# A change to a kernel

A Trainium2 kernel in raw Bass. Each change is traced through the code before it is run; then its result is given, and at the end why.

## The inputs

From the reference program:

~~~python
D_MODEL = 1024
BATCH = 1
SEQ = 512
DEPTH = 2
N_HEADS = 16
N_KV_HEADS = 2
HEAD_DIM = 64
GROUP = N_HEADS // N_KV_HEADS
ROT_DIM = HEAD_DIM // 4
ROPE_THETA = 500000.0
WINDOW = 128
BLOCK = 128
CONV_CH = D_MODEL // 2
CONV_WIDTH = 31
D_FF = -(-(8 * D_MODEL) // (3 * 256)) * 256
EPS = 1e-6
Q_W = N_HEADS * HEAD_DIM
KV_W = N_KV_HEADS * HEAD_DIM
IN_W = Q_W + 2 * KV_W + 2 * CONV_CH + 2 * D_MODEL
SPLITS = tuple(int(s) for s in np.cumsum([Q_W, KV_W, KV_W, CONV_CH, CONV_CH, D_MODEL])[:])
DEPTH_2 = 1
CHUNK = 128
RET_HEADS = 4
RET_DK = 128
RET_DV = 256
RET_QK_W = RET_HEADS * RET_DK
RET_V_W = RET_HEADS * RET_DV
SGU_GROUPS = 4
SGU_W = 1024
SGU_GW = SGU_W // SGU_GROUPS
D_FF_2 = 2816
CONV_W = 3
ROPE_BASE = 10000.0
IN_SPLITS = (RET_QK_W, RET_QK_W, RET_V_W, RET_V_W, SGU_W, SGU_W, D_MODEL, D_MODEL)
IN_W_2 = sum(IN_SPLITS)
_drawn_inputs = setup_inputs
def setup_inputs(seed=0):
    out = dict(first_inputs(seed))
    for name, value in second_inputs(seed + 1).items():
        if name != "x":
            out[name + "_2"] = value
    return out
def setup_inputs(seed=0):
    import zlib
    import numpy as np
    out = dict(_drawn_inputs(seed))
    spreads = {}
    factors = {'norm_mix': 3.009,
     'q_norm': 8.0,
     'k_norm': 8.0,
     'sinks': 18.089,
     'conv_ln_g': 3.41,
     'conv_ln_b': 3.681,
     'sgu_ln_b_2': 20.338,
     'b_spatial_2': 19.359,
     'conv_b_2': 4.06,
     'sgu_ln_g_2': 5.611,
     'g_post_mix_2': 3.79,
     'g_pre_ffn_2': 3.029,
     'g_post_ffn_2': 4.334}
    for name, (base, spread) in spreads.items():
        noise = np.random.default_rng([zlib.crc32(name.encode()), seed]).standard_normal(out[name].shape)
        drawn = base * np.exp(spread * noise) if base else spread * noise
        out[name] = __import__('jax').numpy.asarray(drawn.astype(out[name].dtype))
    for name, factor in factors.items():
        out[name] = (out[name] * factor).astype(out[name].dtype)
    return out
~~~

## The kernel

This version passes the check below. Parts that the changes do not touch are left out, as marked.

~~~python
from contextlib import ExitStack, contextmanager
import concourse.bass as bass
from concourse import mybir
import numpy as np
ALU = mybir.AluOpType
ACT = mybir.ActivationFunctionType
F32 = mybir.dt.float32
F32R = mybir.dt.float32r
P = 128
D = 1024
T = 512
KT = D // P
TB = T // P
DEPTH = 2
HEADS, KV_HEADS, HD = 16, 2, 64
QT = HEADS * HD // P
CONV_CH, TAPS = 512, 31
CT = CONV_CH // P
PADW = T + TAPS - 1
FF = 2816
FT = FF // P
EPS = 1e-6
ROT = HD // 4
RH, DK, DV = 4, 128, 256
SGU_G = 4
DWIN = T + (TB - 1) * P
CH = 2048
HALF = FT // 2 * P
TAPS_U, TAPS_KV = (8, 8, 8, 8), 6
TAPS_ATT = (6, 5) + (QT - 2) * (4,) + (14, 6)
VT = CT - 1
assert sum(TAPS_U) + TAPS_KV + sum(TAPS_ATT) == VT * TAPS
TABLES_DURING = {0: (1, 2), 1: (3,)}
LN_EXP = "natural_log_exp_and_others"
L_UG, L_KV, L_QG, L_GB, L_CO, L_OUT, L_GU, L_DOWN = 4, 2, 8, 4, 2, 4, 22, 16
L_CHUNKS = L_UG + L_KV + L_QG + L_GB + L_CO + L_OUT + L_GU + L_DOWN
S_SV, S_U, S_SGU, S_RET, S_AR, S_RO, S_OUT, S_UP, S_DOWN = 4, 4, 8, 12, 4, 4, 4, 22, 16
L_MM = 102
S_CHUNKS = S_SV + S_U + S_SGU + S_RET + S_AR + S_RO + S_OUT + S_UP + S_DOWN
N_CHUNKS = DEPTH * L_CHUNKS + S_CHUNKS
C_ID, C_ONE, C_BD, C_ROT1, C_SEL, C_ROT2, C_MASK = 0, 128, 256, 384, 512, 768, 896
C_N = 1152
A_QN, A_KN, A_SINK, A_CW, A_CB, A_LG, A_LB, A_GF, A_GN = 0, 1, 2, 18, 142, 146, 150, 154, 162
A_N = 170
B_GP, B_GF, B_GO, B_DL, B_G0, B_CV = 0, 8, 16, 24, 32, 40
B_N = B_CV + 8 * FT
class Loops:
    def __init__(self, eng, name, strides):
        self.eng, self.name, self.strides, self.counts, self.n_loops = eng, name, strides, {}, 0
    def park(self, sem):
        self.eng.sem_inc(sem, 1)
    def count(self, sem):
        if sem.name not in self.counts:
            self.counts[sem.name] = Count(self.eng, sem)
        return self.counts[sem.name]
    @contextmanager
    def loop(self, start, end):
        key = (self.name, self.n_loops)
        self.n_loops += 1
        strides = self.strides.setdefault(key, {})
        with self.eng.Fori(start, end) as i:
            outer = {k: (c.base, c.n) for k, c in self.counts.items()}
            for k, c in self.counts.items():
                if strides.get(k, 0):
                    c.base, c.n = self.eng.snap(c.base + c.n + (i - start) * strides[k]), 0
            before = {k: c.n for k, c in self.counts.items()}
            yield i
            for k, c in self.counts.items():
                strides[k] = c.n - before.get(k, 0)
        for k, c in self.counts.items():
            base, n = outer.get(k, (0, 0))
            c.base, c.n = base, n + (end - start) * strides[k]
class Count:
    def __init__(self, eng, sem):
        self.eng, self.sem, self.base, self.n = eng, sem, 0, 0
    def up(self, by=1):
        self.n += by
        return by
    def skip(self, by=1):
        self.n += by
    def next(self, by=1):
        self.n += by
        return self.base + self.n
    def now(self, back=0):
        return self.base + (self.n - back)
def program(nc, W, X, CONST, PARL, PARS, ROPE1, ROPE2, SGT, DIST, OUT, strides):
    with ExitStack() as ctx:
        def sb(name, shape, dt=F32):
            return ctx.enter_context(nc.sbuf_tensor(name, shape, dt))
        raw = sb("w_raw", [P, 2, CH])
        whi = sb("w_hi", [P, 2, CH], F32R)
        wlo = sb("w_lo", [P, 2, CH], F32R)
# ... lines 93 to 95 left out
        pars = sb("pars", [P, B_N])
        rstd = sb("rstd", [P, T])
        ssum = sb("ssum", [P, T])
# ... lines 99 to 113 left out
        def phase(*tensors):
            made = []
            with ExitStack() as inner:
                for name, shape, dt in tensors:
                    made.append(inner.enter_context(nc.sbuf_tensor(name, shape, dt)))
            return made
        z2, _ = phase(("z2", [P, KT, T], F32), ("z2_pad", [P, KT, T], F32))
        xh = sb("in_hi", [P, KT, T], F32R)
        xl = sb("in_lo", [P, KT, T], F32R)
        acth, actl = phase(("act_hi", [P, FT, T], F32R), ("act_lo", [P, FT, T], F32R))
        (ga, y, apad, qh, ql, kh, kl, vh, vl, pr, pth, ptl, rope1, ems) = phase(
            ("gate_a", [P, KT, T], F32), ("conv_y", [P, CT, T], F32), ("conv_in", [P, CT, PADW], F32),
            ("q_hi", [P, 2, T], F32R), ("q_lo", [P, 2, T], F32R), ("k_hi", [P, 2, T], F32R),
            ("k_lo", [P, 2, T], F32R), ("v_hi", [P, TB, 2, 192], F32R), ("v_lo", [P, TB, 2, 192], F32R),
            ("probs", [P, 2, 4, 256], F32), ("pt_hi", [P, 2, 896], F32R), ("pt_lo", [P, 2, 896], F32R),
            ("rope1", [P, 2, T], F32), ("ems", [P, T], F32))
# ... lines 130 to 154 left out
        def psum(name, shape):
            return ctx.enter_context(nc.psum_tensor(name, shape, F32))
        mm = [psum("mm0", [P, T]), psum("mm1", [P, T])]
        sp = [psum("sp0", [P, 4, 256]), psum("sp1", [P, 4, 256])]
        spf = [t[:, :, :].rearrange("p a b -> p (a b)") for t in sp]
        ob = psum("ob", [P, T])
        mi = psum("misc", [P, T])
        def sem(name):
            return ctx.enter_context(nc.semaphore(name))
        s_x0 = sem("first_tile_loaded")
        s_x1 = sem("x_loaded")
        s_cst = sem("constants_loaded")
        s_par = sem("params_loaded")
        s_tab = sem("sgu_tables_loaded")
        s_tab2 = sem("ret_tables_loaded")
        s_raw = [sem("raw_loaded0"), sem("raw_loaded1")]
        s_whi = sem("w_hi_ready")
        s_w = sem("w_ready")
        s_mm = sem("tile_ready")
        s_half = sem("half_done")
        s_mmf = sem("tile_taken")
# ... lines 176 to 183 left out
        s_sq = sem("square_ready")
        s_sum = sem("square_added")
        s_zs = sem("sum_zeroed")
# ... lines 187 to 195 left out
        s_po = sem("pool_own")
# ... lines 197 to 217 left out
        LEAD = TAPS - 1
        def tile(t, m, lo=0, hi=T):
            if isinstance(m, int):
                return t[:, m, lo:hi]
            return t[:, bass.ds(m, 1), lo:hi].rearrange("p a t -> p (a t)")
        def col(t, c):
            return t[:, c:c + 1] if isinstance(c, int) else t[:, bass.ds(c, 1)]
        def r32(ap):
            return ap.bitcast(F32)
        block = ctx.enter_context(nc.Block())
        @block.sync
        def _(e):
            L = Loops(e, "sp", strides)
            w_free = L.count(s_w)
            def load(n, slot, cols=CH):
                e.wait_ge(s_w, w_free.next())
                e.dma_start(raw[:, slot, 0:cols],
                            W[bass.ds(n, 1), :, 0:cols].rearrange("a p c -> (a p) c")).then_inc(s_raw[slot], 16)
            def stage(n0, pairs, cols=(CH, CH)):
                with L.loop(0, pairs) as i:
                    for c in range(2):
                        load(n0 + i * 2 + c, c, cols[c])
            e.dma_start(x[:, 0:1, :], X[:, 0:1, :]).then_inc(s_x0, 16)
            e.dma_start(pars[:], PARS[:]).then_inc(s_x0, 16)
            load(0, 0)
            e.dma_start(x[:, 1:KT, :], X[:, 1:KT, :]).then_inc(s_x1, 16)
            load(1, 1)
            e.dma_start(cst[:], CONST[:]).then_inc(s_cst, 16)
            with L.loop(0, DEPTH) as l:
                n = e.snap(l * L_CHUNKS)
                e.wait_ge(s_in, l * (2 * KT) + KT)
                e.dma_start(parl[:], PARL[bass.ds(l, 1)].rearrange("a p c -> (a p) c")).then_inc(s_par, 16)
                e.dma_start(rope1[:], ROPE1[:]).then_inc(s_par, 16)
                load(n + 2, 0)
                load(n + 3, 1)
                load(n + L_UG, 0, CH // 2)
                load(n + L_UG + 1, 1, CH // 2)
                stage(n + (L_UG + L_KV), (L_QG + L_GB + L_CO + L_OUT + L_GU) // 2)
                stage(n + (L_CHUNKS - L_DOWN), L_DOWN // 2, (HALF, HALF))
                load(n + L_CHUNKS, 0)
                load(n + (L_CHUNKS + 1), 1)
            n = DEPTH * L_CHUNKS
            e.wait_ge(s_mmf, DEPTH * L_MM + 2)
            sg = SGT[:, 2 * D:].rearrange("p (a g q) -> p a g q", a=2, g=SGU_G)
            for t, src in ((gtab, SGT[:, 0:D]), (btab, SGT[:, D:2 * D]), (bsp, sg[:, 0]), (wspr, sg[:, 1])):
                e.dma_start(t[:], src).then_inc(s_tab, 16)
            stage(n + 2, (S_SV + S_U + S_SGU) // 2 - 1)
            n += S_SV + S_U + S_SGU
            load(n, 0)
            load(n + 1, 1)
            e.wait_ge(s_mmf, DEPTH * L_MM + 16 + 8 + 8 + 16 + 2)
            e.dma_start(rope2[:], ROPE2[:]).then_inc(s_tab2, 16)
# ... lines 270 to 277 left out
        def _(e):
            L = Loops(e, "pool", strides)
# ... lines 280 to 285 left out
            summed.skip(1)
            def add_squares():
                e.wait_ge(s_zs, zeroed.next())
                for k in range(KT):
                    e.wait_ge(s_sq, sq_in.next())
                    if k:
                        e.wait_ge(s_sum, added.now())
                    e.tensor_tensor(ssum[:], ssum[:], sq[:, k % 2, :], ALU.add).then_inc(s_sum, added.up())
            def newton():
                e.wait_ge(s_r2, r2.next())
                e.tensor_tensor(sq[:, 1, :], sq[:, 1, :], tB[:, 0:T], ALU.mult).then_inc(s_po, own.up())
                e.wait_ge(s_po, own.now())
                L.park(s_idle)
                e.tensor_scalar(sq[:, 1, :], sq[:, 1, :], -0.5, 1.5, ALU.mult, ALU.add).then_inc(s_po, own.up())
                e.wait_ge(s_po, own.now())
                e.tensor_tensor(tC[:], tC[:], sq[:, 1, :], ALU.mult).then_inc(s_root, root.up())
            def add_taps(j0, count):
                for j in range(j0, min(j0 + count, TAPS)):
                    e.wait_ge(s_tap, product.next())
                    if j == 0:
                        e.sem_inc(s_acc, summed.up())
                    else:
                        e.wait_ge(s_acc, summed.now())
                        e.tensor_tensor(y[:, VT, :], y[:, VT, :], ssum[:], ALU.add).then_inc(s_acc, summed.up())
            add_squares()
            with L.loop(0, DEPTH) as l:
                e.wait_ge(s_mmf, l * L_MM + 2)
                L.park(s_idle)
                e.memset(apad[:, :, 0:LEAD], 0.0).then_inc(s_zero, zero.up())
                for v in (vh, vl):
                    e.memset(r32(v[:, :, :, 0:64]), 0.0).then_inc(s_zero, zero.up())
                    e.memset(r32(v[:, :, :, 128:192]), 0.0).then_inc(s_zero, zero.up())
                newton()
                for c in range(QT):
# ... lines 320 to 328 left out
        def _(e):
            L = Loops(e, "act", strides)
# ... lines 331 to 339 left out
            taken.skip(2)
            misc_taken.skip(1)
            def prep(slot, cols=CH, after_half=False):
                e.wait_ge(s_raw[slot], raws[slot].next(16))
                if after_half:
                    e.wait_ge(s_half, half.next())
                else:
                    e.wait_ge(s_mm, tiles.now())
                e.activation(whi[:, slot, 0:cols], raw[:, slot, 0:cols], ACT.Copy).then_inc(s_whi, whi_out.up())
            def inverse_root(src, dst, signal=None):
                e.activation(src, src, ACT.Ln).then_inc(s_ao, own.up())
                e.wait_ge(s_ao, own.now())
                told = signal or fn
                e.activation(dst, src, ACT.Exp, scale=-0.5).then_inc(told.sem, told.up())
            def hi(dst, src, scale=1.0):
                e.activation(dst, src, ACT.Copy, scale=scale).then_inc(s_fn, fn.up())
            def square(src, k):
                e.activation(tile(sq, k), src, ACT.Square).then_inc(s_sq, sq_out.up())
            def head_root():
                e.wait_ge(s_msf, misc_taken.next())
                e.activation(sq[:, 1, :], tB[:, 0:T], ACT.Ln).then_inc(s_ao, own.up())
                e.wait_ge(s_ao, own.now())
                e.activation(tC[:], sq[:, 1, :], ACT.Exp, scale=-0.5).then_inc(s_ao, own.up())
                e.wait_ge(s_ao, own.now())
                e.activation(sq[:, 1, :], tC[:], ACT.Square).then_inc(s_r2, r2.up())
            def tap_products(j0, count):
                for j in range(j0, min(j0 + count, TAPS)):
                    w = parl[:, A_CW + VT * TAPS + j:A_CW + VT * TAPS + j + 1]
                    a = apad[:, VT, j:j + T]
                    e.wait_ge(s_acc, summed.now())
                    summed.skip(1)
                    if j == 0:
                        e.activation(y[:, VT, :], a, ACT.Identity, scale=w,
                                     bias=parl[:, A_CB + VT:A_CB + VT + 1]).then_inc(s_tap, product.up())
                    else:
                        e.activation(ssum[:], a, ACT.Copy, scale=w).then_inc(s_tap, product.up())
            e.wait_ge(s_x0, 32)
            prep(0)
            for k in range(KT):
                if k == 1:
                    e.wait_ge(s_x1, 16)
                e.wait_ge(s_sum, added.next())
                hi(xh[:, k, :], x[:, k, :], pars[:, B_G0 + k:B_G0 + k + 1])
                square(x[:, k, :], k % 2)
            prep(1)
            with L.loop(0, DEPTH) as l:
                e.preload_act_table_set(LN_EXP)
                e.wait_ge(s_msf, misc_taken.next())
                e.activation(rstd[:], ems[:], ACT.Ln).then_inc(s_ao, own.up())
                e.wait_ge(s_ao, own.now())
                e.activation(rstd[:], rstd[:], ACT.Exp, scale=-0.5).then_inc(s_fn, fn.up())
                for c in range(L_UG):
                    tiles.skip(2)
# ... lines 393 to 398 left out
                e.activation(sq[:, 1, :], pr[:, 0, 0:2, :].rearrange("p a b -> p (a b)"),
                             ACT.Square).then_inc(s_sqq, sqq.up())
                e.preload_act_table_set(LN_EXP)
                e.wait_ge(s_par, par.next(32))
# ... lines 403 to 406 left out
                for c in range(QT + 2):
                    if c < QT:
                        e.wait_ge(s_mm, tiles.next())
                        e.activation(sq[:, 0, :], mm[0][:], ACT.Square).then_inc(s_sqq, sqq.up())
                        tap_products(4 * c, 1)
                    if c >= 2:
# ... lines 413 to 484 left out
                with L.loop(0, L_OUT // 2) as i:
                    for c in range(2):
                        for d in range(2):
                            m = i * 4 + (2 * c + d)
                            tiles.skip(1)
                            if d:
                                prep(c)
                            e.wait_ge(s_sum, added.next())
                            e.wait_ge(s_mmf, taken.next())
                            hi(tile(xh, m), tile(x, m), col(parl, m + A_GF))
# ... lines 495 to 497 left out
                inverse_root(tD[:], rstd[:])
                def gated(m, c, cols=CH):
                    tiles.skip(2)
                    prep(c, cols)
                    e.wait_ge(s_mmf, taken.next())
                    e.activation(tC[:], tA[:, 0:T], ACT.Silu).then_inc(s_fn, fn.up())
                    taken.skip(1)
                    e.wait_ge(s_val, val.next())
                    hi(tile(acth, m), tD[:])
                with L.loop(0, L_GU // 2 - 1) as i:
                    gated(i * 2, 0)
                    gated(i * 2 + 1, 1)
                gated(FT - 2, 0, HALF)
                gated(FT - 1, 1, HALF)
                def down(m, d, cols=HALF):
                    prep(0, cols, after_half=True)
                    tiles.skip(1)
                    prep(1, cols)
                    e.wait_ge(s_sum, added.next())
                    e.wait_ge(s_mmf, taken.next())
                    hi(tile(xh, m), tile(x, m), col(parl, m + A_GN))
                    square(tile(x, m), d)
                with L.loop(0, KT // 2 - 1) as i:
                    down(i * 2, 0)
                    down(i * 2 + 1, 1)
# ... lines 523 to 569 left out
            def decay_table(hd):
                e.wait_ge(s_val, val.next())
                e.activation(dtab[:, hd, :], dtab[:, hd, :], ACT.Exp).then_inc(s_fn, fn.up())
            decay_table(0)
            def v_hi(b):
                tiles.skip(1)
                e.wait_ge(s_mmf, taken.next())
                hi(rvh[:, b, :], sq[:, b // 2, DV * (b % 2):DV * (b % 2) + DV])
            def head_squares():
                misc_taken.skip(1)
                for d in range(2):
                    e.wait_ge(s_val, val.next())
                    e.activation(sq[:, d, :], (tC, tD)[d][:], ACT.Square).then_inc(s_fn, fn.up())
            def output_root():
                e.preload_act_table_set(LN_EXP)
                e.wait_ge(s_msf, misc_taken.next())
                inverse_root(sq[:, 0, :], sq[:, 1, :])
# ... lines 587 to 657 left out
            def gated_conv(m, c, cols=CH):
                tiles.skip(2)
                taken.skip(2)
                e.wait_ge(s_val, val.next())
                e.activation(tC[:], tC[:], ACT.Gelu_apprx_tanh).then_inc(s_fn, fn.up())
                prep(c, cols)
                e.wait_ge(s_val, val.next())
                hi(tile(acth, m), tD[:])
# ... lines 666 to 670 left out
            def down2(m, d, more=True):
                if more:
                    prep(0, HALF, after_half=True)
                tiles.skip(1)
                if more:
                    prep(1, HALF)
                e.wait_ge(s_sum, added.next())
                e.wait_ge(s_mmf, taken.next())
                square(tile(z2, m), d)
# ... lines 680 to 688 left out
        def _(e):
            L = Loops(e, "dve", strides)
# ... lines 691 to 703 left out
            w_out.skip(2)
            taken.skip(2)
            own.skip(1)
            misc_taken.skip(1)
            tiles.skip(1)
            TT, TS, STT = e.tensor_tensor, e.tensor_scalar, e.scalar_tensor_tensor
            def step(ins):
                ins.then_inc(s_do, own.up())
                e.wait_ge(s_do, own.now())
            def prep(slot, cols=CH):
                e.wait_ge(s_whi, whi_in.next())
                TT(wlo[:, slot, 0:cols], raw[:, slot, 0:cols], r32(whi[:, slot, 0:cols]),
                   ALU.subtract).then_inc(s_w, w_out.up())
            def take(dst, bank, op_in=None):
                e.wait_ge(s_mm, tiles.next())
                TT(dst, mm[bank][:], rstd[:] if op_in is None else op_in, ALU.mult).then_inc(s_mmf, taken.up())
            def mean_square(n, dst):
                e.wait_ge(s_ms, misc.next())
                TS(dst, mi[:], 1.0 / n, EPS, ALU.mult, ALU.add).then_inc(s_msf, misc_taken.up())
            def input_norm(dst, zero=True):
                mean_square(D, dst)
                if zero:
                    e.memset(ssum[:], 0.0).then_inc(s_zs, zs.up())
                e.wait_ge(s_fn, fn.next())
            def lo(dst, src, hi_, out=None):
                e.wait_ge(s_fn, fn.next())
                told = out or sub
                TT(dst, src, r32(hi_), ALU.subtract).then_inc(told.sem, told.up())
            def in_lo(m, g):
                e.wait_ge(s_fn, fn.next())
                STT(tile(xl, m), tile(x, m), g, r32(tile(xh, m)), ALU.mult, ALU.subtract).then_inc(s_in, in_out.up())
            e.memset(ssum[:], 0.0).then_inc(s_zs, zs.up())
            e.wait_ge(s_x0, 32)
            prep(0)
            for k in range(KT):
                in_lo(k, pars[:, B_G0 + k:B_G0 + k + 1])
            prep(1)
            first = TAPS_U[0] + TAPS_U[1]
            taps = [(0, j) for j in range(first)]
            for t in range(VT - 1):
                more = TAPS - first
                taps += [tj for j in range(more) for tj in ((t, first + j), (t + 1, j))]
                first = more
            taps += [(VT - 1, j) for j in range(first, TAPS)]
            assert sorted(taps) == [(t, j) for t in range(VT) for j in range(TAPS)]
            def convolve(count):
                for t, j in taps[at[0]:at[0] + count]:
                    w = parl[:, A_CW + t * TAPS + j:A_CW + t * TAPS + j + 1]
                    a = apad[:, t, j:j + T]
                    if j == 0:
                        TS(y[:, t, :], a, w, parl[:, A_CB + t:A_CB + t + 1], ALU.mult, ALU.add).then_inc(s_do, own.up())
                    else:
                        e.wait_ge(s_do, own.now(own.n - tapped[t]))
                        STT(y[:, t, :], a, w, y[:, t, :], ALU.mult, ALU.add).then_inc(s_do, own.up())
                    tapped[t] = own.n
                at[0] += count
            with L.loop(0, DEPTH) as l:
# ... lines 761 to 895 left out
                for m in range(KT + 1):
                    if m < KT:
# ... lines 898 to 902 left out
                        e.wait_ge(s_mmf, taken.now())
                        TT(merged[m % 2][:, 0:T], branch, ga[:, m, :], ALU.add).then_inc(s_val, val.up())
                    if m:
                        lo(ml[:, m - 1, :], merged[(m - 1) % 2][:, 0:T], mh[:, m - 1, :])
                    if m in (3, KT):
                        prep(m // KT)
                with L.loop(0, L_OUT // 2) as i:
                    for c in range(2):
                        for d in range(2):
                            m = i * 4 + (2 * c + d)
                            e.wait_ge(s_mm, tiles.next())
                            TT(tile(x, m), mm[d][:], tile(x, m), ALU.add).then_inc(s_mmf, taken.up())
                            in_lo(m, col(parl, m + A_GF))
# ... lines 916 to 918 left out
                L.park(s_idle)
                def gated(m, c, cols=CH):
                    take(tA[:, 0:T], 0)
                    take(tB[:, 0:T], 1)
                    prep(c, cols)
                    e.wait_ge(s_fn, fn.next())
                    e.wait_ge(s_mmf, taken.now())
                    TT(tD[:], tC[:], tB[:, 0:T], ALU.mult).then_inc(s_val, val.up())
                    lo(tile(actl, m), tD[:], tile(acth, m))
                with L.loop(0, L_GU // 2 - 1) as i:
                    gated(i * 2, 0)
                    gated(i * 2 + 1, 1)
                gated(FT - 2, 0, HALF)
                gated(FT - 1, 1, HALF)
                def down(m, d, cols=HALF):
                    prep(0, cols)
                    e.wait_ge(s_mm, tiles.next())
                    TT(tile(x, m), mm[d][:], tile(x, m), ALU.add).then_inc(s_mmf, taken.up())
                    in_lo(m, col(parl, m + A_GN))
                    prep(1, cols)
                with L.loop(0, KT // 2 - 1) as i:
                    down(i * 2, 0)
                    down(i * 2 + 1, 1)
                down(KT - 2, 0)
                down(KT - 1, 1, CH)
# ... lines 944 to 961 left out
            TS(rt[:], ob[:, 0:TB], 1.0 / D, EPS, ALU.mult, ALU.add).then_inc(s_of, o_taken.up())
            e.memset(ssum[:], 0.0).then_inc(s_zs, zs.up())
            e.wait_ge(s_fn, fn.next())
            with L.loop(0, S_SV // 2) as i:
# ... lines 966 to 1008 left out
            def decay_table(h):
                step(TS(dtab[:, h, :], dist[:, 0, :], lg[:, h:h + 1], None, ALU.mult))
                STT(dtab[:, h, :], dist[:, 1, :], lg[:, RH + h:RH + h + 1], dtab[:, h, :],
                    ALU.mult, ALU.add).then_inc(s_val, val.up())
                fn.skip(1)
            e.wait_ge(s_tab2, 32)
            decay_table(0)
            def v_take(b):
                e.wait_ge(s_mm, tiles.next())
                vt = sq[:, b // 2, DV * (b % 2):DV * (b % 2) + DV]
                TS(vt, mm[b % 2][:, 0:DV], rt[:, b:b + 1], None, ALU.mult).then_inc(s_mmf, taken.up())
                lo(rvl[:, b, :], vt, rvh[:, b, :])
            def rotate(src, scale, dst_hi, dst_lo):
                STT(tC[:], src[:, 0:T], scale, rope2[:, 0, :], ALU.mult, ALU.mult).then_inc(s_do, own.up())
                e.wait_ge(s_ms, misc.next())
                STT(tD[:], mi[:], scale, rope2[:, 1, :], ALU.mult, ALU.mult).then_inc(s_msf, misc_taken.up())
                e.wait_ge(s_msf, misc_taken.now())
                TT(tC[:], tC[:], tD[:], ALU.add).then_inc(s_val, val.up())
                lo(dst_lo[:], tC[:], dst_hi[:], qo)
            def centre():
                e.wait_ge(s_ms, misc.next())
                TS(sq[:, 1, :], mi[:], 1.0 / DV, None, ALU.mult).then_inc(s_msf, misc_taken.up())
                e.wait_ge(s_msf, misc_taken.now())
                TT(tC[:], tC[:], sq[:, 1, :], ALU.subtract).then_inc(s_val, val.up())
                TT(tD[:], tD[:], sq[:, 1, :], ALU.subtract).then_inc(s_val, val.up())
                e.wait_ge(s_fn, fn.next(2))
                TT(sq[:, 0, :], sq[:, 0, :], sq[:, 1, :], ALU.add).then_inc(s_rot, rot.up())
            def gate_output(hd):
                mean_square(DV, sq[:, 0, :])
                e.wait_ge(s_fn, fn.next())
                for t in (tC, tD):
                    TT(t[:], t[:], sq[:, 1, :], ALU.mult).then_inc(s_do, own.up())
                for d, t in ((0, tC), (1, tD)):
                    e.wait_ge(s_do, own.now(1 - d))
                    m = 2 * hd + d
                    TT(og[:, m, :], t[:], og[:, m, :], ALU.mult).then_inc(s_og, ogs.up())
# ... lines 1045 to 1146 left out
            def down2(m, d, more=True):
                if more:
                    prep(0, HALF)
                e.wait_ge(s_mm, tiles.next())
                e.tensor_copy(tile(z2, m), mm[d][:]).then_inc(s_mmf, taken.up())
                if more:
                    prep(1, HALF)
# ... lines 1154 to 1167 left out
        def _(e):
            L = Loops(e, "pe", strides)
# ... lines 1170 to 1177 left out
            MM = e.matmul
            def mm3(out, ah, al, bh, bl, first, last, **kw):
                MM(out, ah, bh, start=first, stop=False, **kw)
                MM(out, ah, bl, start=False, stop=False, **kw)
                return MM(out, al, bh, start=False, stop=last, **kw)
            def product(bank, slot, at, hi_, lo_, ks, ready=None, first=True, last=True):
                for j, k in enumerate(ks):
                    if ready is not None:
                        e.wait_ge(ready.sem, ready.next())
                    a = slice((at + j) * P, (at + j + 1) * P)
                    ins = mm3(mm[bank][:], whi[:, slot, a], wlo[:, slot, a], hi_[:, k, :], lo_[:, k, :],
                              first and j == 0, last and j == len(ks) - 1)
                return ins
            def out_tile(bank, slot, at, hi_, lo_, n_k, ready=None):
                e.wait_ge(s_mmf, taken.next())
                product(bank, slot, at, hi_, lo_, range(n_k), ready).then_inc(s_mm, tiles.up())
            def small(lhs, rhs, src=None):
                if src is not None:
                    e.wait_ge(src.sem, src.next())
                e.wait_ge(s_msf, misc_taken.next())
                MM(mi[:], lhs, rhs, start=True, stop=True).then_inc(s_ms, misc.up())
            def token_sums():
                e.wait_ge(s_cst, 16)
                e.wait_ge(s_sum, added.next(KT))
                small(ones, ssum[:])
            def pair(hi_, lo_, ready=None, norm=False):
                for c in range(2):
                    e.wait_ge(s_w, w_in.next())
                    for d in range(2):
                        out_tile(d, c, KT * d, hi_, lo_, KT, ready if c == d == 0 else None)
                        if norm and c == d == 0:
                            token_sums()
            def down():
                def two(ready):
                    for d in range(2):
                        e.wait_ge(s_w, w_in.next())
                        e.wait_ge(s_mmf, taken.next())
                        ins = product(d, 0, 0, acth, actl, range(FT // 2), None if d else ready, last=False)
                        ins.then_inc(s_half, half.up())
                        e.wait_ge(s_w, w_in.next())
                        ins = product(d, 1, 0, acth, actl, range(FT // 2, FT), None if d else ready, first=False)
                        ins.then_inc(s_mm, tiles.up())
                two(sub)
                with L.loop(1, KT // 2):
                    two(None)
            def attend(s, h):
                a = slice(64 * h, 64 * h + 64)
                for n in range(TB):
                    k0 = max(n - 1, 0) * P
                    qs = slice(n * P, (n + 1) * P)
                    ks = slice(k0, (n + 1) * P)
                    ins = mm3(sp[h][:, n, (P if n == 0 else 0):256], qh[a, s % 2, qs], ql[a, s % 2, qs],
                              kh[a, s // 4, ks], kl[a, s // 4, ks], True, True)
                ins.then_inc(s_s, scores.up())
            def turn(h):
                e.wait_ge(s_p, probs.next())
                for j in range(TB):
                    ins = e.transpose(spf[h][:, 256 * j:256 * j + P], pr[:, h, j, P:256], ident)
                    if j + 1 < TB:
                        ins = e.transpose(spf[h][:, 256 * j + P:256 * j + 256], pr[:, h, j + 1, 0:P], ident)
                ins.then_inc(s_pt, pt.up())
            def weigh(s):
                e.wait_ge(s_ptl, ptlo.next(2))
                for h in range(2):
                    for j in range(TB):
                        n = 2 * P if j + 1 < TB else P
                        v = slice(64 - 64 * h, 192 - 64 * h)
                        cs = slice(256 * j, 256 * j + n)
                        ins = mm3(ob[:, j * P:j * P + n], vh[:, j, s // 4, v], vl[:, j, s // 4, v],
                                  pth[:, h, cs], ptl[:, h, cs], h == j == 0, h == 1 and j == TB - 1,
                                  skip_group_check=True)
                ins.then_inc(s_o, o_out.up())
            with L.loop(0, DEPTH) as l:
                pair(xh, xl, inp, norm=True)
                with L.loop(1, L_UG // 2):
                    pair(xh, xl)
                e.wait_ge(s_w, w_in.next())
                out_tile(0, 0, 0, xh, xl, KT)
                e.wait_ge(s_w, w_in.next())
                out_tile(1, 1, 0, xh, xl, KT)
                small(bd, sq[:, 1, :], sqq)
                for c in range(QT + 2):
                    e.wait_ge(s_w, w_in.next())
                    out_tile(0, c % 2, 0, xh, xl, KT)
                    if c >= 2:
# ... lines 1263 to 1288 left out
                    if c < QT:
                        e.wait_ge(s_mmf, taken.now(-1))
                        small(rot1, tD[:])
                e.wait_ge(s_w, w_in.next())
                out_tile(0, 0, 0, xh, xl, KT)
                out_tile(1, 0, KT, xh, xl, KT)
                small(ones, tA[:, 0:T], rot)
                e.wait_ge(s_w, w_in.next())
                out_tile(0, 1, 0, xh, xl, KT)
                small(ones, tA[:, 0:T], rot)
                out_tile(1, 1, KT, xh, xl, KT)
                for m in range(KT):
                    if m % 4 == 0:
                        e.wait_ge(s_w, w_in.next())
                    out_tile(m % 2, m // 4, CT * (m % 4), cvh, cvl, CT, None if m else sub)
                pair(mh, ml, sub)
# ... lines 1305 to 1309 left out
                down()
            def token_major(slot, bank, b, ready=None):
                e.wait_ge(s_mmf, taken.next())
                ts = slice(b * P, (b + 1) * P)
                for k in range(KT):
                    if ready is not None:
                        e.wait_ge(ready.sem, ready.next())
                    ws = slice(256 * k, 256 * k + 256)
                    ins = mm3(mm[bank][:, 0:256], xh[:, k, ts], xl[:, k, ts], whi[:, slot, ws], wlo[:, slot, ws],
                              k == 0, k == KT - 1)
                ins.then_inc(s_mm, tiles.up())
            e.wait_ge(s_w, w_in.next())
            token_major(0, 0, 0, inp)
            token_sums()
            for b in range(TB):
                ins = MM(ob[:, b:b + 1], ssum[:, b * P:(b + 1) * P], ones[:, 0:1], start=True, stop=True)
            ins.then_inc(s_o, o_out.up())
            for b in range(1, TB):
                token_major(0, b % 2, b)
            e.wait_ge(s_w, w_in.next())
            for b in range(TB):
                token_major(1, b % 2, b)
            with L.loop(1, S_SV // 2):
                for c in range(2):
                    e.wait_ge(s_w, w_in.next())
                    for b in range(TB):
                        token_major(c, b % 2, b)
# ... lines 1337 to 1339 left out
            for ct in range(KT):
                e.wait_ge(s_mmf, taken.next())
                for n in range(TB):
                    ins = mm3(mm[ct % 2][:, n * P:(n + 1) * P], svh[:, n, ct * P:(ct + 1) * P],
                              svl[:, n, ct * P:(ct + 1) * P], wsph[:, ct // 2, :], wspl[:, ct // 2, :], True, True)
                ins.then_inc(s_mm, tiles.up())
            def gate_and_out(ready):
                e.wait_ge(s_w, w_in.next())
                out_tile(0, 0, 0, xh, xl, KT)
                out_tile(1, 0, KT, xh, xl, KT)
                e.wait_ge(s_w, w_in.next())
                out_tile(0, 1, 0, yh, yl, KT, ready)
                out_tile(1, 1, KT, yh, yl, KT)
# ... lines 1353 to 1425 left out
def rope_tables(theta, rot, width):
    half = rot // 2
    inv = (np.float32(theta) ** (-np.arange(0, rot, 2, dtype=np.float32) / np.float32(rot))).astype(np.float32)
    ang = (np.arange(T, dtype=np.float32)[:, None] * inv[None, :]).astype(np.float32)
    t = np.zeros((P, 2, T), np.float32)
    t[:, 0] = 1.0
    for base in range(0, P, width):
        for d in range(half):
            for r in (base + d, base + d + half):
                t[r, 0] = np.cos(ang[:, d])
                t[r, 1] = np.sin(ang[:, d])
    return t
def distances():
    d = np.arange(DWIN)[None, :] - (TB - 1) * P - np.arange(P)[:, None]
    return np.stack([np.maximum(d, 0), np.maximum(-d, 0)], 1).astype(np.float32)
def kernel(**inputs):
# ... lines 1442 to 1444 left out
    W = np.zeros((N_CHUNKS, P, CH), np.float32)
    at = [0]
    def tiles_chunk(*tiles):
        c = 0
        for m, c0 in tiles:
            kt = m.shape[0] // P
            W[at[0], :, c:c + kt * P] = m[:, c0:c0 + P].reshape(kt, P, P).transpose(1, 0, 2).reshape(P, kt * P)
            c += kt * P
        at[0] += 1
    def columns_chunk(m, c0):
        W[at[0]] = m[:, c0:c0 + 256].reshape(KT, P, 256).transpose(1, 0, 2).reshape(P, CH)
        at[0] += 1
    def all_tiles(m):
        for c in range(0, KT, 2):
            tiles_chunk((m, c * P), (m, (c + 1) * P))
    def up_chunks(m):
        for t in range(FT):
            tiles_chunk((m, t * P), (m, FF + t * P))
    def down_chunks(m):
        for c in range(KT):
            for h in range(2):
                tiles_chunk((m[h * HALF:(h + 1) * HALF], c * P))
    parl = np.zeros((DEPTH, P, A_N), np.float32)
    pars = np.zeros((P, B_N), np.float32)
# ... lines 1469 to 1472 left out
    for l in range(DEPTH):
# ... lines 1474 to 1487 left out
        p[:, A_QN] = np.tile(a["q_norm"][l], 2)
        p[:, A_KN] = np.tile(a["k_norm"][l], 2)
# ... lines 1490 to 1533 left out
    for _ in range(2):
        nc = bacc.Bacc("TRN2", target_bir_lowering=False, num_devices=1)
        args = [nc.dram_tensor(f"in_{n}_dram", v.shape, F32, kind="ExternalInput").ap() for n, v in arrays.items()]
        args.append(nc.dram_tensor("out_0_dram", (P, KT, T), F32, kind="ExternalOutput").ap())
# ... lines 1538 to 1542 left out
~~~

## The check

Each version is built for the chip and then run in the instruction-level simulator with its race detector on. The run must end, and the outputs must be finite and agree with the reference within bounds. A version can fail by a data race, a semaphore race, a deadlock, NaN or inf, wrong values, a read of memory that it has not written, or a refusal by the build. The simulator fills memory that was never written with NaN and refuses most reads of bytes that still belong to an earlier tile. The race detector takes semaphore waits and drains, with what follows from them, as order. Queue order serves between TensorE's matmuls and transposes, except in the row-tile case below; on another engine it does not order a compute instruction's write after an earlier compute instruction's read, whatever the distance. It also counts as data races, when nothing orders them, two engines on one PSUM bank and 32-partition quadrant, reads included; two matmuls from different row tiles of one tiling mode into one bank and quadrant; and two Pool instructions in which different Q7 cores both read or both write the same 16 partitions, the cores being counted from each operand's start partition. A wait on an engine's compute instruction covers its earlier compute instructions. Most reads of SBUF or PSUM bytes last written under another tensor's name are refused, padding included.

## Change 1, to the kernel above

~~~diff
--- before.py
+++ after.py
@@ -30,6 +30,7 @@
 TAPS_ATT = (6, 5) + (QT - 2) * (4,) + (14, 6)
 VT = CT - 1
 assert sum(TAPS_U) + TAPS_KV + sum(TAPS_ATT) == VT * TAPS
+POOL_SQ = 3
 TABLES_DURING = {0: (1, 2), 1: (3,)}
 LN_EXP = "natural_log_exp_and_others"
 L_UG, L_KV, L_QG, L_GB, L_CO, L_OUT, L_GU, L_DOWN = 4, 2, 8, 4, 2, 4, 22, 16
@@ -239,12 +240,16 @@
                         load(n0 + i * 2 + c, c, cols[c])
             e.dma_start(x[:, 0:1, :], X[:, 0:1, :]).then_inc(s_x0, 16)
             e.dma_start(pars[:], PARS[:]).then_inc(s_x0, 16)
-            load(0, 0)
-            e.dma_start(x[:, 1:KT, :], X[:, 1:KT, :]).then_inc(s_x1, 16)
+            load(0, 0, CH // 2)
+            e.dma_start(x[:, 1:4, :], X[:, 1:4, :]).then_inc(s_x1, 16)
+            e.dma_start(raw[:, 0, CH // 2:CH],
+                        W[0:1, :, CH // 2:CH].rearrange("a p c -> (a p) c")).then_inc(s_raw[0], 16)
+            e.dma_start(x[:, 4:KT, :], X[:, 4:KT, :]).then_inc(s_x1, 16)
             load(1, 1)
             e.dma_start(cst[:], CONST[:]).then_inc(s_cst, 16)
             with L.loop(0, DEPTH) as l:
                 n = e.snap(l * L_CHUNKS)
+                w_free.skip(1)
                 e.wait_ge(s_in, l * (2 * KT) + KT)
                 e.dma_start(parl[:], PARL[bass.ds(l, 1)].rearrange("a p c -> (a p) c")).then_inc(s_par, 16)
                 e.dma_start(rope1[:], ROPE1[:]).then_inc(s_par, 16)
@@ -257,6 +262,7 @@
                 load(n + L_CHUNKS, 0)
                 load(n + (L_CHUNKS + 1), 1)
             n = DEPTH * L_CHUNKS
+            w_free.skip(1)
             e.wait_ge(s_mmf, DEPTH * L_MM + 2)
             sg = SGT[:, 2 * D:].rearrange("p (a g q) -> p a g q", a=2, g=SGU_G)
             for t, src in ((gtab, SGT[:, 0:D]), (btab, SGT[:, D:2 * D]), (bsp, sg[:, 0]), (wspr, sg[:, 1])):
@@ -307,7 +313,20 @@
                     else:
                         e.wait_ge(s_acc, summed.now())
                         e.tensor_tensor(y[:, VT, :], y[:, VT, :], ssum[:], ALU.add).then_inc(s_acc, summed.up())
-            add_squares()
+            def first_squares():
+                for k in range(POOL_SQ):
+                    e.wait_ge(s_x1 if k else s_x0, 16 if k else 32)
+                    e.tensor_tensor(ga[:, k, :], x[:, k, :], x[:, k, :], ALU.mult).then_inc(s_po, own.up())
+                    if k:
+                        e.wait_ge(s_po, own.now())
+                        last = e.tensor_tensor(ga[:, 0, :], ga[:, 0, :], ga[:, k, :], ALU.add)
+                        if k + 1 < POOL_SQ:
+                            last.then_inc(s_po, own.up())
+                        else:
+                            last.then_inc(s_sum, 1)
+                sq_in.skip(KT - POOL_SQ)
+                added.skip(KT)
+            first_squares()
             with L.loop(0, DEPTH) as l:
                 e.wait_ge(s_mmf, l * L_MM + 2)
                 L.park(s_idle)
@@ -346,6 +365,10 @@
                 else:
                     e.wait_ge(s_mm, tiles.now())
                 e.activation(whi[:, slot, 0:cols], raw[:, slot, 0:cols], ACT.Copy).then_inc(s_whi, whi_out.up())
+            def prep_rest(loads=0):
+                if loads:
+                    e.wait_ge(s_raw[0], raws[0].next(loads))
+                e.activation(whi[:, 0, CH // 2:CH], raw[:, 0, CH // 2:CH], ACT.Copy).then_inc(s_whi, whi_out.up())
             def inverse_root(src, dst, signal=None):
                 e.activation(src, src, ACT.Ln).then_inc(s_ao, own.up())
                 e.wait_ge(s_ao, own.now())
@@ -373,14 +396,24 @@
                                      bias=parl[:, A_CB + VT:A_CB + VT + 1]).then_inc(s_tap, product.up())
                     else:
                         e.activation(ssum[:], a, ACT.Copy, scale=w).then_inc(s_tap, product.up())
+            def first_hi(ks):
+                for k in ks:
+                    hi(xh[:, k, :], x[:, k, :], pars[:, B_G0 + k:B_G0 + k + 1])
+            def first_square(ks):
+                for k in ks:
+                    e.activation(ga[:, k, :], x[:, k, :], ACT.Square).then_inc(s_sq, sq_out.up())
+            e.preload_act_table_set(LN_EXP)
             e.wait_ge(s_x0, 32)
-            prep(0)
-            for k in range(KT):
-                if k == 1:
-                    e.wait_ge(s_x1, 16)
-                e.wait_ge(s_sum, added.next())
-                hi(xh[:, k, :], x[:, k, :], pars[:, B_G0 + k:B_G0 + k + 1])
-                square(x[:, k, :], k % 2)
+            first_hi((0,))
+            prep(0, CH // 2)
+            e.wait_ge(s_x1, 16)
+            first_hi(range(1, 4))
+            prep_rest(16)
+            first_square((3,))
+            e.wait_ge(s_x1, 32)
+            first_hi(range(4, KT))
+            first_square(range(4, KT))
+            added.skip(KT)
             prep(1)
             with L.loop(0, DEPTH) as l:
                 e.preload_act_table_set(LN_EXP)
@@ -510,7 +543,9 @@
                 gated(FT - 2, 0, HALF)
                 gated(FT - 1, 1, HALF)
                 def down(m, d, cols=HALF):
-                    prep(0, cols, after_half=True)
+                    prep(0, min(cols, CH // 2) if cols == CH else cols, after_half=True)
+                    if cols == CH:
+                        prep_rest()
                     tiles.skip(1)
                     prep(1, cols)
                     e.wait_ge(s_sum, added.next())
@@ -710,9 +745,9 @@
             def step(ins):
                 ins.then_inc(s_do, own.up())
                 e.wait_ge(s_do, own.now())
-            def prep(slot, cols=CH):
+            def prep(slot, cols=CH, first=0):
                 e.wait_ge(s_whi, whi_in.next())
-                TT(wlo[:, slot, 0:cols], raw[:, slot, 0:cols], r32(whi[:, slot, 0:cols]),
+                TT(wlo[:, slot, first:cols], raw[:, slot, first:cols], r32(whi[:, slot, first:cols]),
                    ALU.subtract).then_inc(s_w, w_out.up())
             def take(dst, bank, op_in=None):
                 e.wait_ge(s_mm, tiles.next())
@@ -732,11 +767,23 @@
             def in_lo(m, g):
                 e.wait_ge(s_fn, fn.next())
                 STT(tile(xl, m), tile(x, m), g, r32(tile(xh, m)), ALU.mult, ALU.subtract).then_inc(s_in, in_out.up())
-            e.memset(ssum[:], 0.0).then_inc(s_zs, zs.up())
+            def first_lo(ks):
+                for k in ks:
+                    in_lo(k, pars[:, B_G0 + k:B_G0 + k + 1])
             e.wait_ge(s_x0, 32)
-            prep(0)
-            for k in range(KT):
-                in_lo(k, pars[:, B_G0 + k:B_G0 + k + 1])
+            first_lo((0,))
+            prep(0, CH // 2)
+            e.wait_ge(s_x1, 16)
+            first_lo(range(1, 4))
+            prep(0, CH, CH // 2)
+            e.wait_ge(s_x1, 32)
+            first_lo(range(4, KT))
+            for k in range(POOL_SQ + 1, KT):
+                e.wait_ge(s_sq, k - POOL_SQ + 1)
+                step(TT(ga[:, POOL_SQ, :], ga[:, POOL_SQ, :], ga[:, k, :], ALU.add))
+            e.wait_ge(s_sum, 2 + 1)
+            step(TT(ssum[:], ga[:, 0, :], ga[:, POOL_SQ, :], ALU.add))
+            e.sem_inc(s_sum, KT - 1)
             prep(1)
             first = TAPS_U[0] + TAPS_U[1]
             taps = [(0, j) for j in range(first)]
@@ -931,7 +978,11 @@
                 gated(FT - 2, 0, HALF)
                 gated(FT - 1, 1, HALF)
                 def down(m, d, cols=HALF):
-                    prep(0, cols)
+                    if cols == CH:
+                        prep(0, CH // 2)
+                        prep(0, CH, CH // 2)
+                    else:
+                        prep(0, cols)
                     e.wait_ge(s_mm, tiles.next())
                     TT(tile(x, m), mm[d][:], tile(x, m), ALU.add).then_inc(s_mmf, taken.up())
                     in_lo(m, col(parl, m + A_GN))
@@ -1200,6 +1251,17 @@
                 e.wait_ge(s_cst, 16)
                 e.wait_ge(s_sum, added.next(KT))
                 small(ones, ssum[:])
+            def first_pair():
+                e.wait_ge(s_w, w_in.next())
+                out_tile(0, 0, 0, xh, xl, KT, inp)
+                e.wait_ge(s_w, w_in.next())
+                e.wait_ge(s_mmf, taken.next())
+                product(1, 0, KT, xh, xl, range(KT // 2), last=False)
+                token_sums()
+                product(1, 0, KT + KT // 2, xh, xl, range(KT // 2, KT), first=False).then_inc(s_mm, tiles.up())
+                e.wait_ge(s_w, w_in.next())
+                for d in range(2):
+                    out_tile(d, 1, KT * d, xh, xl, KT)
             def pair(hi_, lo_, ready=None, norm=False):
                 for c in range(2):
                     e.wait_ge(s_w, w_in.next())
@@ -1248,7 +1310,7 @@
                                   skip_group_check=True)
                 ins.then_inc(s_o, o_out.up())
             with L.loop(0, DEPTH) as l:
-                pair(xh, xl, inp, norm=True)
+                first_pair()
                 with L.loop(1, L_UG // 2):
                     pair(xh, xl)
                 e.wait_ge(s_w, w_in.next())
@@ -1318,7 +1380,7 @@
                     ins = mm3(mm[bank][:, 0:256], xh[:, k, ts], xl[:, k, ts], whi[:, slot, ws], wlo[:, slot, ws],
                               k == 0, k == KT - 1)
                 ins.then_inc(s_mm, tiles.up())
-            e.wait_ge(s_w, w_in.next())
+            e.wait_ge(s_w, w_in.next(2))
             token_major(0, 0, 0, inp)
             token_sums()
             for b in range(TB):
~~~

### Trace

**Step 1. Hunks in order.**
- Constant `POOL_SQ = 3`.
- SP prologue: chunk 0 is loaded in two halves, both on `s_raw[0]`. `x[:, 1:KT]` is split into 1:4 and 4:KT, both on `s_x1`.
- SP: `w_free.skip(1)` at each layer's start and once after the layers.
- Pool: `first_squares` writes `ga[0..2]` and gives `s_po` and one `s_sum`.
- ACT: `prep_rest`; new prologue with squares into `ga[3..7]`; `down` splits the CH prep.
- DVE: `prep(first=)`; new prologue that sums into `ssum`; `down` splits likewise.
- PE: `first_pair` replaces `pair(..., norm=True)`; the S part waits `w_in.next(2)`.

**Step 2. Does `s_w` stay in step?** `w_out.skip(2)` shows a starting value of 2. DVE now releases half, half, chunk 1, which gives 3, 4, 5. SP waits 1 for chunk 0 and 2 for chunk 1, skips 3, then waits 4 for chunk 2 (both halves) and 5 for chunk 3. At the end of a layer `down(KT-1, 1, CH)` releases two halves and then slot 1. SP's skip at the next layer's start, or after the loop, follows the two `load(n + L_CHUNKS...)` calls that belong to those chunks. On PE `first_pair` waits three times and the S part waits `next(2)` before slot 0. The counts agree in every layer.

**Step 3. Slot 0 in halves.** `CH // 2` is 1024, which is `KT * P`. Tile 0 reads columns 0..1023 and tile 1 reads from `KT`, so each wait covers its columns. In `down`, `prep_rest()` has no wait of its own, but `prep(0, ..., after_half=True)` just before it on ACT waited for the whole load (one DMA there) and for `s_half`. The old contents of `whi` are free, and DVE waits on `s_whi` for each half. Closed.

**Step 4. Square sums.** Pool: multiply 0; multiply 1, wait `own.now()`, add; multiply 2, wait, which covers the earlier add, then add with `s_sum` +1. ACT gives `s_sq` 1..5 for `ga[3..7]`. DVE waits `k - POOL_SQ + 1`: k=4 waits 2, k=7 waits 5. Each DVE add ends in `step`, so the chain through `ga[3]` is ordered.

Is `wait_ge(s_sum, 3)` right? ACT formerly waited 1, 2, 3 for k=0, 1, 2 with two `sq` slots, which implies a start of 2; the line that sets it is left out. Then 2+1 is Pool's last add, and DVE adds 7 after its final `step`, making 10. That equals 2 plus the eight counts PE expects from `added.next(KT)`. Pool and ACT both skip KT, and Pool's `sq_in.skip(5)` equals ACT's five squares.

The first memset and its `zeroed.next()` leave together, and `ssum` is written whole by the last TT. These counts hold.

**Step 5. `ga` bytes.** `ga` shares space with `acth` through `phase`, but neither has been written before this prologue. Every element read is first written under the name `ga`. ACT enters the layer through `s_msf`, which follows PE's sum and so DVE's last `ga` read and, through `s_sum`, Pool's. Later `ga` writes are in left-out lines. No fault is shown.

**Step 6. `first_pair`.** Bank 1's group is open while `token_sums` writes `mi`, another PSUM tensor. The first product has `first=True, last=False` and the second `first=False`, so the group is continued. `taken.next()` occurs four times, as in `pair`. `inp` is waited eight times in the first tile. DVE has released both halves before it needs `s_ms`, so no cycle appears.

**Step 7. The split loads and their intermediate waits.** SP issues:
`e.dma_start(x[:, 1:4, :], X[:, 1:4, :]).then_inc(s_x1, 16)`
and, with only the raw half between them,
`e.dma_start(x[:, 4:KT, :], X[:, 4:KT, :]).then_inc(s_x1, 16)`.
No wait on SP stands between the two. ACT, DVE and Pool all do `wait_ge(s_x1, 16)` and then read `x[:, 1]` to `x[:, 3]`.

Can the 16 come from somewhere other than the first DMA? The Trainium skill (DMA: Bandwidth & Descriptors) states that a DMA's 16 counts come from up to 16 engines that finish independently, that completion is not FIFO per issuing engine, and that two DMAs in flight on one semaphore can pass the earlier one's threshold before it has landed. With 12 counts from the first and 4 from the second, the wait passes while parts of x 1:4 are missing. Being on one SP queue does not order their increments. The suspicion stands.

**Step 8. The same form on `s_raw[0]`.** `load(0, 0, CH // 2)` and the second-half DMA both add 16 to `s_raw[0]`, again with no wait between. `prep(0, CH // 2)` waits `raws[0].next(16)`, which is 16, while the second half may be in flight, and reads the first half. Only the later 32 in `prep_rest(16)` is safe.

Does any earlier wait hold back the second DMA? `load`'s `w_free` wait is 1, met at the start, and comes before the first half. Nothing follows it. Elsewhere the shared semaphores visible here are waited at their full count: `s_x0` at 32, `s_par` by 32, `s_tab` at 64, `s_tab2` at 32. Other `raw` loads into a slot are separated by `s_w`. The intermediate waits are new with this change.

**Step 9. Remaining places.** The Pool and DVE operands are SBUF only and legal for their engines. `in_lo` takes `s_fn` in the order 0, 1..3, 4..7, matching ACT's `hi` calls. `raws[0]` ends at 32 and the next load gives 48, so later counts agree. The lines that would show other users of `s_x1` are left out.

**Step 10. Weighing.** Arithmetic, counts and buffer reuse trace clean. The faults are `wait_ge(s_x1, 16)` and the first wait on `s_raw[0]`, each of which increments of two unordered DMAs can meet. The simulated order may deliver the right data, so wrong values are less likely than a report about the wait itself. The forecast is a semaphore race at the first such wait, with a remaining chance that the checker takes one queue's DMAs as ordered.

Verdict before the run: it fails with a semaphore race (chance of passing: 27 in 100).

### Result

The version failed with a semaphore race.

~~~text
SemaphoreRace: Activation (I-811) waits for semaphore $106 raw_loaded0 >= 16, which can be met by SP (I-55) (incremented it to 16) and also by SP (I-57) (incremented it to 32): on hardware the wait may pass after either.
~~~

## Trying a fix

Step 8 found this fault: I-811 is the `raws[0].next(16)` wait in `prep(0, CH // 2)`, I-55 the first-half load, I-57 the second-half load. The same slip is step 7's `wait_ge(s_x1, 16)`. Each later DMA needs its own semaphore.

~~~diff
--- before.py
+++ after.py
@@ -165,4 +165,6 @@
         s_x0 = sem("first_tile_loaded")
         s_x1 = sem("x_loaded")
+        s_x2 = sem("x_rest_loaded")
+        s_rest = sem("raw_rest_loaded")
         s_cst = sem("constants_loaded")
         s_par = sem("params_loaded")
@@ -244,6 +246,6 @@
             e.dma_start(x[:, 1:4, :], X[:, 1:4, :]).then_inc(s_x1, 16)
             e.dma_start(raw[:, 0, CH // 2:CH],
-                        W[0:1, :, CH // 2:CH].rearrange("a p c -> (a p) c")).then_inc(s_raw[0], 16)
-            e.dma_start(x[:, 4:KT, :], X[:, 4:KT, :]).then_inc(s_x1, 16)
+                        W[0:1, :, CH // 2:CH].rearrange("a p c -> (a p) c")).then_inc(s_rest, 16)
+            e.dma_start(x[:, 4:KT, :], X[:, 4:KT, :]).then_inc(s_x2, 16)
             load(1, 1)
             e.dma_start(cst[:], CONST[:]).then_inc(s_cst, 16)
@@ -368,5 +370,5 @@
             def prep_rest(loads=0):
                 if loads:
-                    e.wait_ge(s_raw[0], raws[0].next(loads))
+                    e.wait_ge(s_rest, loads)
                 e.activation(whi[:, 0, CH // 2:CH], raw[:, 0, CH // 2:CH], ACT.Copy).then_inc(s_whi, whi_out.up())
             def inverse_root(src, dst, signal=None):
@@ -411,5 +413,5 @@
             prep_rest(16)
             first_square((3,))
-            e.wait_ge(s_x1, 32)
+            e.wait_ge(s_x2, 16)
             first_hi(range(4, KT))
             first_square(range(4, KT))
@@ -777,5 +779,5 @@
             first_lo(range(1, 4))
             prep(0, CH, CH // 2)
-            e.wait_ge(s_x1, 32)
+            e.wait_ge(s_x2, 16)
             first_lo(range(4, KT))
             for k in range(POOL_SQ + 1, KT):
~~~

Each prologue wait of 16 now has one DMA behind it. `s_raw[0]` stands at 16 after chunk 0, and ACT's `raws[0]` also stands at 16, so the next load gives 32 on both sides. Two semaphores are added. The remaining risk lies in left-out lines: another wait on `s_do`, whose count grows by five in the new DVE prologue, or the starting value 2 of `s_sum`. A second fault may have been hidden, but a pass is likelier. Chance of passing: 77 in 100.

The patched version passed the check.

The run confirms that the patched version passes the check; it was not run on a chip. The patch cures the fault on `s_raw[0]` and mends `s_x1`, whose hunks no run tested alone. It keeps every split load and gives up no overlap. "Each later DMA needs its own semaphore" is too strong: an SP wait for the first DMA's full count, before the second is issued, would also do. The forecast's risks about `s_do` and `s_sum` were guesses at left-out lines.

## Why change 1 failed

The deciding rule is stated by the message ("may pass after either") and, with its mechanism, by the Trainium skill's DMA page: engines finish independently, so a shared count can mix two DMAs. Before the change one DMA filled a slot, and the next load into it first waited `w_free.next()` on `s_w`. A run on a chip could read stale data: the DMA page reports stale partitions on trn2 in this pattern.

The trace in hindsight. Step 8 decided it. Step 7 found the same form on `s_x1`. That second fault is not named by the message, and its own report is not run. The patched version removes it with `s_x2`.

One false detail in step 7: "ACT, DVE and Pool all do `wait_ge(s_x1, 16)` and then read `x[:, 1]` to `x[:, 3]`". Pool loops over `range(POOL_SQ)`, which is 0 to 2, so it reads only `x[:, 1]` and `x[:, 2]` after that wait.

Step 4's starting value of 2 for `s_sum` was inferred from the old waits, because the line that sets it is left out. The result settles step 10's doubt about whether the checker takes one queue's DMAs as ordered: for the increments of these two loads it does not.

To carry over. When a change splits one DMA into several and waits for the first part alone, check that each part with its own wait has its own semaphore, or that the issuer, before it issues the later part, waits for the earlier part's full count or for a signal that follows the consumer's wait; issue from one queue does not order their increments.
